# A change to a kernel

A Trainium2 kernel in raw Bass. Each change is traced through the code before it is run; then its result is given, and at the end why.

## The inputs

From the reference program:

~~~python
D_MODEL = 1024
BATCH = 1
SEQ = 512
DEPTH = 2
PLE_DIM = 256
MLA_HEADS = 8
MLA_NOPE = 64
MLA_ROPE = 32
MLA_V = 64
MLA_QK = MLA_NOPE + MLA_ROPE
MLA_Q_LORA = 384
MLA_KV_LORA = 128
ROPE_THETA = 10000.0
Q_BLOCK = 128
FNET_GROUPS = 4
GQA_Q_HEADS = 8
GQA_KV_HEADS = 2
GQA_GROUP = GQA_Q_HEADS // GQA_KV_HEADS
GQA_HEAD_DIM = 64
WINDOW = 128
WIN_BLOCK = 128
FFN_DIM = -(-8 * D_MODEL // (3 * 256)) * 256
RMS_EPS = 1e-6
IN_SPLITS = (MLA_Q_LORA, MLA_KV_LORA, MLA_ROPE,
             GQA_Q_HEADS * GQA_HEAD_DIM, GQA_KV_HEADS * GQA_HEAD_DIM, GQA_KV_HEADS * GQA_HEAD_DIM,
             D_MODEL, D_MODEL, D_MODEL)
IN_COLS = sum(IN_SPLITS)
HEAD_DIM = 64
A_HEADS = 8
B_HEADS = 4
DILATED_CONFIGS = ((128, 1), (512, 4), (2048, 16))
MAX_WINDOW = 2048
A_WIDTH = A_HEADS * HEAD_DIM
B_QK_WIDTH = B_HEADS * 2 * HEAD_DIM
B_V_WIDTH = B_HEADS * 2 * HEAD_DIM
ATTN_IN = 3 * A_WIDTH + 2 * B_QK_WIDTH + B_V_WIDTH
ATTN_OUT = A_WIDTH + B_V_WIDTH
LRU_WIDTH = D_MODEL
def setup_inputs(seed=0):
    out = dict(first_inputs(seed))
    for name, value in second_inputs(seed + 1).items():
        if name != "x":
            out[name + "_2"] = value
    return out
def setup_inputs(seed=0):
    import zlib
    import numpy as np
    out = dict(_drawn_inputs(seed))
    spreads = {}
    factors = {'mla_q_norm': 4.023,
     'gqa_sink': 5.316,
     'attn_norm_2': 6.695,
     'a_q_norm_2': 8.0,
     'a_k_norm_2': 8.0,
     'b_q_norm_2': 8.0,
     'b_k_norm_2': 8.0,
     'b_sub_norm_2': 8.0,
     'b_lam_q1_2': 7.848,
     'b_lam_k1_2': 8.0,
     'rec_norm_2': 8.0,
     'rec_conv_b_2': 5.307,
     'rec_gate_a_b_2': 58.297,
     'rec_gate_x_b_2': 56.971,
     'ffn_norm_2': 5.825,
     'ffn_conv_b_2': 8.0}
    for name, (base, spread) in spreads.items():
        noise = np.random.default_rng([zlib.crc32(name.encode()), seed]).standard_normal(out[name].shape)
        drawn = base * np.exp(spread * noise) if base else spread * noise
        out[name] = __import__('jax').numpy.asarray(drawn.astype(out[name].dtype))
    for name, factor in factors.items():
        out[name] = (out[name] * factor).astype(out[name].dtype)
    return out
~~~

## The kernel

This version passes the check below. Parts that the changes do not touch are left out, as marked.

~~~python
from contextlib import ExitStack
import numpy as np
import concourse.bass as bass
from concourse import mybir
P = 128
SEQ = 512
ST = SEQ // P
DM = 1024
DT = DM // P
LAYERS = 2
FFN1 = 2816
FT1 = FFN1 // P
FFN2 = 3 * DM
FT2 = FFN2 // P
MLA_H, MLA_QK, MLA_NOPE, MLA_ROPE, MLA_V = 8, 96, 64, 32, 64
# ... lines 16 to 19 left out
DIL_H, DIFF_H = 8, 4
# ... lines 21 to 27 left out
FGROUP = 256
# ... lines 29 to 45 left out
QK_CHUNKS, CHUNK_VB, CHUNK_VA = (0, 1, 3, 4), 2, 5
CHUNK_STEPS = 16
# ... lines 48 to 65 stand in the diff
AHEAD = 3
BANKS = 4
# ... lines 68 to 76 left out
    at, n = {}, 0
# ... lines 78 to 88 left out
        at[name] = n
# ... lines 90 to 158 left out
        self.kind, self.reps, self.units, self.tiles, self.per = kind, reps, units, tiles, per
# ... lines 160 to 164 left out
        self.out, self.l, self.proj, self.rope, self.qk, self.att = out, l, proj, rope, qk, att
        self.norm, self.taps, self.ahead, self.put_off = norm, taps, ahead, put_off
        self.late, self.res = False, res
        self.tables, self.halves, self.begun, self.cq, self.op_hi = None, False, False, None, 0
        self.rows, self.second = None, None
    def at(self, signal, k, r=0):
        return self.base.get(signal, 0) + r * self.per.get(signal, 0) + k
    def unit(self, j, r=0):
        return self.u0 + r * self.units + j
    def bank(self, k):
        if self.kind in HOSTS:
# ... lines 176 to 178 left out
        if self.kind in HOSTS:
# ... lines 180 to 187 left out
def plan():
    steps, count = [], {}
    at = [0, 0]
    def add(kind, reps=1, units=0, tiles=0, per=(), **opt):
        st = Stage(kind, reps, units, tiles, dict(per), u0=at[0], t0=at[1], base=dict(count), **opt)
# ... lines 193 to 208 left out
    def operand(src, dst, gain, n, stat, y=None, gy=None, t=0, made=None, ahead=None):
# ... lines 210 to 214 left out
        return add("operand", per=per, src=src, dst=dst, gain=gain, n=n, stat=stat, y=y, gy=gy, t=t, made=made,
                   ahead={k: early(v) if v >= AHEAD else v for k, v in (ahead or {}).items()})
# ... lines 217 to 243 left out
        host.att = add("carried", per=per, mode=mode, heads=groups, out=out, **opt)
# ... lines 245 to 282 left out
        bm.att.qk, heads.att = heads, bm.att
# ... lines 284 to 314 left out
    v.att = banded()
    v.res = residual("O2", DT, "ffn_norm_20")
    v.res.halves = True
# ... lines 318 to 338 left out
def build(nc, wall, wnyq, xin, pin, posi, posc, cols, consts, gmask, dft, dftc, dil, lamv, out_):
    with ExitStack() as ctx:
        KB = 1024
# ... lines 342 to 357 left out
        WRAW = place("WRAW", [P, SLOTS, BLOCKS * P])
        WLO = place("WLO", [P, SLOTS, BLOCKS * P], F32R, at=w_at)
        WHI = place("WHI", [P, SLOTS, BLOCKS * P], F32R)
# ... lines 361 to 363 left out
        RBX = place("RBX", [P, SEQ])
        CONST, ONES = place("CONST", [P, P + MLA_QK + 1]), place("ONES", [P, 1])
        IDENT, ROT, INVF = CONST[:, 0:P], CONST[:, P:P + MLA_QK], CONST[:, P + MLA_QK:P + MLA_QK + 1]
# ... lines 367 to 382 left out
        GQ = place("GQ", [P, 2], at=o_at + 16 * KB + 160)
# ... lines 384 to 387 left out
        def work(name, shape, at, dt=F32):
# ... lines 389 to 416 left out
        HQ, SGY = work("HQ", [P, 16, SEQ], 64), work("SGY", [P, 2, SEQ], 96)
# ... lines 418 to 431 left out
        ps = [ctx.enter_context(nc.psum_tensor(f"ps{b}", [P, SEQ], F32)) for b in range(8)]
# ... lines 433 to 436 left out
        wt_hi, wt_lo, first_lo = sem("wt_hi"), sem("wt_lo"), sem("first_lo")
# ... lines 438 to 444 left out
        S = {}
# ... lines 446 to 449 left out
        for st in STEPS:
            for name in st.per:
                sig(name)
        def repeat(e, st, body, peel=0):
# ... lines 454 to 463 left out
        def col(name, t=0):
            c = COL[name] + t
            return COLS[:, c:c + 1] if isinstance(c, int) else COLS[:, bass.ds(c, 1)]
# ... lines 467 to 474 left out
        def maps_of(st, q):
            return 1 if differential(st, pairs_of(st)[q][0]) else 2
        def singles(st):
            return DIFF_H * ST if st.mode == "banded" else 0
        def maps_before(st, q):
            return q + max(0, q - singles(st))
        def map_at(st, q, c):
            return maps_before(st, q) + c
        def copied(st, n):
            if st.mode != "banded" or n < singles(st):
                return "turned_copied", n + 1
            half_ = (n - singles(st)) // 2
            return ("second_copied", half_ + 1) if n % 2 else ("turned_copied", singles(st) + half_ + 1)
        def pair_of_map(st, n):
            one = singles(st)
            return n if n < one else one + (n - one) // 2
        def pairs_of(st):
            return [(g, t) for g in range(st.heads) for t in range(ST)]
        def probs_at(st, q, c=None):
            k = q % ring(st)
            A, s = (SG, 2 * k) if k < 2 else ((SGY, TM)[k - 2] if st.mode == "banded" else SGX, 0)
            return A[:, s:s + 2, :] if c is None else A[:, s + c, :]
        def carried(st):
            return st.kind == "carried"
# ... lines 499 to 502 left out
            return PT2[:, i, :] if i < 8 else QKV[:, i % 4, (i - 8) // 4 * SEQ:((i - 8) // 4 + 1) * SEQ]
# ... lines 504 to 532 stand in the diff
            return KH01[:, h, :] if h < 2 else KH23[:, h - 2, :] if h < 4 else KH47[:, h - 4, :]
        def key_tile(i):
# ... lines 535 to 547 left out
        def placed_at(f):
            return f % 4 + 4 * (f // 8) + 8 * (f // 4 % 2)
        def bias_at(g, c):
            return BT2[:, g if g < DIFF_H else 2 * (g % 2) + c, :]
        def qk_chunk(m):
            c = m // CHUNK_STEPS
            return QK_CHUNKS.index(c) if c in QK_CHUNKS else None
        def normed_at(i, s, n=1):
            c = QK_CHUNKS[i // 4]
            return QKV[:, s, c * SEQ + i % 4 * P:c * SEQ + (i % 4 + n) * P]
# ... lines 558 to 576 left out
        def _(sp):
            for h, u in ((None, 0), (0, None), (1, None), (2, None), (None, 1), (3, None), (4, None), (None, 2), (None, 3)):
# ... lines 579 to 581 left out
                else:
                    sp.dma_start(WRAW[:, u, :], wall[u]).then_inc(raw[u], 16)
# ... lines 584 to 597 left out
        def _(pe):
# ... lines 599 to 759 left out
            def mla_heads(st):
                hi, lo = pair["CQ"]
                k = 0
                for j in range(4):
                    weights(st.unit(j))
                    s = st.unit(j) % SLOTS
                    for c in range(2):
                        pe.wait_ge(bank_free[st.bank(k)], st.use(k))
                        for i in range(QT):
                            if k == 0:
                                pe.wait_ge(S["operand_ready"], st.op + i + 1)
# ... lines 771 to 777 left out
                pe.wait_ge(S["operand_ready"], st.op + QT + 1)
                vals = slice(MLA_H * MLA_NOPE, MLA_H * P)
                for i in range(ST):
# ... lines 781 to 789 left out
                    pe.matmul(o, hi[:, QT, at], WLO[:, s, vals], start=False, stop=True).then_inc(S["part_multiplied"] if i < ST - 1 else unit_used, 1)
# ... lines 791 to 821 left out
                    pe.wait_ge(S["exp_ready"], st.at("exp_ready", 0))
            def scores(st, q):
# ... lines 824 to 830 stand in the diff
                for c in range(2):
# ... lines 832 to 841 left out
            def turn(st, q):
                for c in range(2):
                    n = map_at(st, q, c)
                    if n >= 2:
                        name, count = copied(st, n - 2)
                        pe.wait_ge(S[name], st.at(name, count))
# ... lines 848 to 850 left out
            def turn_map(st, q, c):
                g, t = pairs_of(st)[q]
                a, b = spans(st.mode, t)
                n = map_at(st, q, c)
                if differential(st, g):
                    pe.wait_ge(S["maps_joined"], st.at("maps_joined", q + 1))
                else:
                    pe.wait_ge(S["probs_ready"], st.at("probs_ready", n - singles(st) + 1))
                for k in range(b - a):
                    cut = slice(k * P, (k + 1) * P)
                    mm = pe.transpose(turn_bank(st, n)[:, cut], probs_at(st, q, c)[:, cut], IDENT[:, :])
                mm.then_inc(S["probs_turned"], 1)
            def turn_free(st, use):
                if use in BEFORE:
                    name, count = turn_read(st, BEFORE[use])
                    pe.wait_ge(S[name], st.at(name, count))
            def value_products(st, q):
# ... lines 868 to 870 left out
                for c in range(maps_of(st, q)):
                    name, count = copied(st, m + c)
                    pe.wait_ge(S[name], st.at(name, count))
# ... lines 874 to 882 stand in the diff
                    for kt in range(a, b):
# ... lines 884 to 899 left out
            def branch_mla(st):
                att = st.att
                attention_ready(att)
                pe.wait_ge(S["operand_ready"], st.op + st.kt)
# ... lines 904 to 982 left out
            def opening_first(st):
                for i in range(DT + 5):
                    for j in range(3):
# ... lines 986 to 991 left out
                        if 1 <= t <= DT:
                            pe.wait_ge(S["operand_ready"], st.op + t)
# ... lines 994 to 1003 left out
            def opening_fast(st):
                for j in range(2):
                    opened(st, j)
                for i in range(DT):
                    pe.wait_ge(S["operand_ready"], st.op + i + 1)
# ... lines 1009 to 1018 left out
            def loop_h(st):
                def body(r):
                    if isinstance(r, int) and r == 0:
                        (opening_fast if st.kind == "conv_ffn" else opening_slow)(st)
# ... lines 1023 to 1026 left out
            def qkv(st):
                att = st.att
# ... lines 1029 to 1039 stand in the diff
                        out_spread(att, SPREAD[m])
                    if m in SCORED:
                        if SCORED[m] == 0:
                            attention_ready(att)
                        scores(att, SCORED[m])
                    for q in MULTIPLIED.get(m, ()):
# ... lines 1046 to 1053 left out
                alone(st, att, st.res)
            def rows_copied(st, c):
                for s in range(ST):
                    pe.wait_ge(bank_free[st.bank(4 * c + s)], st.use(4 * c + s) + 1)
# ... lines 1058 to 1084 stand in the diff
                at, u = slice(s * P, (s + 1) * P), st.unit(j) % SLOTS
                o, w = ps[st.bank(j // 4 * 4 + s)][:, :], slice(t % 2 * SEQ, (t % 2 + 1) * SEQ)
                pe.matmul(o, HH[:, t, at], WHI[:, u, w], start=t == 0, stop=False)
                pe.matmul(o, HH[:, t, at], WLO[:, u, w], start=False, stop=False)
            def rows_low(st, j, s, t):
                at, u = slice(s * P, (s + 1) * P), st.unit(j) % SLOTS
                return pe.matmul(ps[st.bank(j // 4 * 4 + s)][:, :], HL[:, t, at], WHI[:, u, t % 2 * SEQ:(t % 2 + 1) * SEQ],
# ... lines 1092 to 1102 left out
            def opening_rows(st):
                for t in range(DT - 2):
# ... lines 1105 to 1112 left out
                    pe.wait_ge(S["operand_ready"], st.op + t + 1)
# ... lines 1114 to 1119 left out
                pe.wait_ge(S["operand_ready"], st.op + DT)
                for s in range(ST):
# ... lines 1122 to 1130 stand in the diff
                    opened(st, j)
                for n in range(n0, n1):
                    i = (n + DIL_H // 2) % DT
                    pe.wait_ge(S["operand_ready"], st.op + n + 1)
                    mm = part(st, j, j, pair[st.src], i, n == 0, n == DT - 1)
                if n1 == DT:
                    mm.then_inc(unit_used, 1)
# ... lines 1138 to 1156 left out
            def ple_first(st):
                pe.wait_ge(S["operand_ready"], st.op + 2)
# ... lines 1159 to 1169 left out
            def recurrent(st):
                def gates(j, k0, n0):
                    weights(st.unit(j))
                    sl = st.unit(j) % SLOTS
                    for m in range(4):
                        pe.wait_ge(S["operand_ready"], st.at("operand_ready", n0 + m + 1))
# ... lines 1176 to 1198 left out
        def _(act):
# ... lines 1200 to 1249 left out
            def operand(st):
# ... lines 1251 to 1254 left out
                for i in range(st.n):
# ... lines 1256 to 1262 left out
                    scale = dict(scale=col(st.gain, i)) if st.gain else {}
# ... lines 1264 to 1431 left out
            def exponentials(st, q):
# ... lines 1433 to 1439 left out
                for c in range(2):
                    p = probs_at(st, q, c)
                    x, w_, scale = {"mla": (score_bank(st, q, c), w, MLA_QK ** -0.5), "gqa": (p, w + 1, 1.0)}.get(mode, (p, w, 1.0))
# ... lines 1443 to 1447 left out
            def turned_copy(st, q, c):
                g, t = pairs_of(st)[q]
                a, b = spans(st.mode, t)
                n, slots = map_at(st, q, c), 4 if carried(st) else TURNED
                if n >= slots:
                    act.wait_ge(S["pair_multiplied"], st.at("pair_multiplied", pair_of_map(st, n - slots) + 1))
                act.wait_ge(S["probs_turned"], st.at("probs_turned", n + 1))
                act.activation(turned_at(st, n)[:, 0:(b - a) * P], turn_bank(st, n)[:, 0:(b - a) * P], ACT.Copy).then_inc(S["turned_copied"], 1)
# ... lines 1456 to 1487 left out
            def swiglu(st):
                def body(r):
# ... lines 1490 to 1492 left out
                    for j in range(4):
# ... lines 1494 to 1496 left out
                        else:
                            act.wait_ge(S["product_ready"], st.at("product_ready", 1 + j // 2, r))
                            act.activation(tile_of(r * 2 + j // 2, F1H), TM[:, j // 2, :], ACT.Copy).then_inc(S["operand_hi_ready"], 1)
# ... lines 1500 to 1502 left out
            def ple_load(st):
                act.wait_ge(S["operand_ready"], st.op + DT)
                act.dma_start(PT_IN[:, :, :], pin[st.l].rearrange("t p s -> p t s")).then_inc(S["ple_loaded"], 16)
            def ple_in(st):
                act.wait_ge(S["ple_loaded"], st.made.at("ple_loaded", 16))
                for t in range(2):
                    act.activation(POH[:, t, :], PT_IN[:, t, :], ACT.Copy).then_inc(S["operand_hi_ready"], 1)
            def ple_first(st):
                split_of(st, 0)
                for m in range(4):
# ... lines 1513 to 1516 left out
                    act.activation(ple_at(st.t + m), ps[st.bank(m)][:, :], ACT.Copy).then_inc(bank_free[st.bank(m)], 1)
# ... lines 1518 to 1536 left out
            def tables2(st):
# ... lines 1538 to 1540 left out
                act.activation(LR[:, 1, :], LR[:, 0, :], ACT.Exp, scale=-1.0).then_inc(S["table_exps_ready"], 1)
            def qkv(st):
                att = st.att
                split_of(st, 1)
# ... lines 1545 to 1554 stand in the diff
                    j, s = divmod(m - 2, ST)
                    if j % 4 == 3 and qk_chunk(m - 2) is not None:
                        act.wait_ge(bank_free[st.bank(j - 3 + s)], st.use(j - 3 + s) + 1)
                        head_square(att, qk_chunk(m - 2), s)
                    if m - 2 in HEAD_DONE:
                        out_square(att, HEAD_DONE[m - 2])
                    if m - 1 in SPREAD:
                        out_hi(att, SPREAD[m - 1])
# ... lines 1563 to 1566 left out
                for k in range(ALONE, 32 + 4):
# ... lines 1568 to 1573 left out
                    if k in PAIR_DONE:
                        g = DIFF_H + PAIR_DONE[k]
                        act.wait_ge(S["pair_multiplied"], att.at("pair_multiplied", 4 * g + 4))
                        act.activation(O2H[:, out_tile(g), :], out_bank(att, g)[:, :], ACT.Copy).then_inc(S["operand_hi_ready"], 1)
            def rows_copy(st, c, s):
# ... lines 1579 to 1583 left out
                act.activation(QKV[:, s, c * SEQ:(c + 1) * SEQ], ps[st.bank(k)][:, :], ACT.Copy, scale=RC["X"][:, s:s + 1]).then_inc(bank_free[st.bank(k)], 1)
            def head_square(st, c, s):
# ... lines 1586 to 1588 left out
                act.activation(SQ[:, n % 2, :], normed_at(4 * c, s, 4), ACT.Square).then_inc(S["qk_square_ready"], 1)
# ... lines 1590 to 1596 stand in the diff
                act.wait_ge(S["group_copied"], st.at("group_copied", h + 1))
                act.activation(ACC[:, :], UB[h % 2][:, :], ACT.Square).then_inc(S["out_square_ready"], 1)
            def out_hi(st, h):
                act.wait_ge(S["out_scaled"], st.at("out_scaled", h + 1))
                act.activation(O2H[:, out_tile(h), :], UB[h % 2][:, :], ACT.Copy).then_inc(S["operand_hi_ready"], 1)
            def conv_tail(st, k, r, w, bias, taps):
                act.wait_ge(bank_free[st.bank(k)], st.use(k, r) + 1)
                act.activation(conv_ps[k][:, :], U[:, k, taps - 1:taps - 1 + SEQ], ACT.Identity, scale=w, bias=bias).then_inc(S["conv_begun"], 1)
            def conv_ffn(st):
                def body(r):
                    for j in range(4):
# ... lines 1608 to 1613 left out
                        else:
                            act.wait_ge(S["product_ready"], st.at("product_ready", 1 + j // 2, r))
                            act.activation(tile_of(r * 2 + j // 2, F2H), SG[:, j, :], ACT.Copy).then_inc(S["operand_hi_ready"], 1)
                repeat(act, st, body, 1)
            def recurrent(st):
                def conv_begun(t):
                    k = t if t < 4 else 9 + t
                    act.wait_ge(bank_free[st.bank(k)], st.use(k) + 1)
                    act.activation(conv_ps[t % 4][:, :], U[:, t % 4, 3:3 + SEQ], ACT.Identity, scale=col("rec_conv_w_20_3", t),
                                   bias=col("rec_conv_b_20", t)).then_inc(S["conv_begun"], 1)
                def conv_hi(t):
                    act.wait_ge(S["conv_tap_added"], st.at("conv_tap_added", 3 * t + 3))
                    act.activation(XRH[:, t, :], XR[:, t, :], ACT.Copy).then_inc(S["operand_hi_ready"], 1)
# ... lines 1627 to 1716 left out
        def _(dve):
# ... lines 1718 to 1725 left out
            def angles(st):
                n = 0
                def step(ins):
# ... lines 1729 to 1778 left out
                            dve.scalar_tensor_tensor(lo[:, t, :], x, col(st.gain, i - 1), h, ALU.mult, ALU.subtract).then_inc(S["operand_ready"], 1)
                        else:
                            dve.tensor_tensor(lo[:, t, :], x, h, ALU.subtract).then_inc(S["operand_ready"], 1)
# ... lines 1782 to 1802 left out
                    dve.tensor_tensor(lo, src, hi.bitcast(F32), ALU.subtract).then_inc(S["operand_ready"], 1)
                else:
                    dve.scalar_tensor_tensor(lo, src, gain, hi.bitcast(F32), ALU.mult, ALU.subtract).then_inc(S["operand_ready"], 1)
# ... lines 1806 to 1918 left out
            def scaled(st, k, r, dst, src=None, rb=None, const=None):
                src = ps[st.bank(k)][:, :] if src is None else src
                rb = RBX[:, :] if rb is None else rb
                if const is None:
                    ins = dve.tensor_tensor(dst, src, rb, ALU.mult)
                else:
                    ins = dve.scalar_tensor_tensor(dst, src, const, rb, ALU.mult, ALU.mult)
# ... lines 1926 to 1942 left out
            def proj(st):
# ... lines 1944 to 1947 left out
                for k in range(len(dst)):
# ... lines 1949 to 1960 left out
                    for kv in range(2):
                        for h in range(2):
                            copied = dve.tensor_tensor(K2[half(h), kv, :], ps[st.bank(k)][half(kv), :], RBX[half(h), :], ALU.mult)
# ... lines 1964 to 2010 left out
            def scores_read(st, q):
# ... lines 2012 to 2057 left out
            def second_copy(st, q):
                g, t = pairs_of(st)[q]
                a, b = spans(st.mode, t)
                n = map_at(st, q, 1)
                if n >= TURNED:
                    dve.wait_ge(S["pair_multiplied"], st.at("pair_multiplied", pair_of_map(st, n - TURNED) + 1))
                dve.wait_ge(S["probs_turned"], st.at("probs_turned", n + 1))
                dve.tensor_copy(turned_at(st, n)[:, 0:(b - a) * P], turn_bank(st, n)[:, 0:(b - a) * P]).then_inc(S["second_copied"], 1)
# ... lines 2066 to 2101 left out
            def ple_in(st):
                for t in range(2):
                    dve.wait_ge(S["operand_hi_ready"], st.at("operand_hi_ready", t + 1))
                    dve.tensor_tensor(POL[:, t, :], PT_IN[:, t, :], POH[:, t, :].bitcast(F32), ALU.subtract).then_inc(S["operand_ready"], 1)
# ... lines 2106 to 2115 left out
            def tables2(st):
# ... lines 2117 to 2121 left out
                dve.tensor_tensor(LS[:, 1:2], LE[:, 1:2], LE[:, 0:1], ALU.subtract).then_inc(S["tables_stepped"], 1)
                dve.wait_ge(S["tables_stepped"], st.at("tables_stepped", 3))
                dve.tensor_scalar(LS[:, 1:2], LS[:, 1:2], LAM_INIT, None, ALU.subtract).then_inc(S["tables_stepped"], 1)
                dve.memset(LS[:, 0:1], 1.0).then_inc(S["tables_stepped"], 1)
                dve.tensor_scalar(SUBG[:, :], col("b_sub_norm_20"), 1.0 - LAM_INIT, None, ALU.mult).then_inc(S["tables_stepped"], 1)
                dve.tensor_scalar(GQ[:, 0:1], col("a_q_norm_20"), HD ** -0.5, None, ALU.mult)
                dve.tensor_scalar(GQ[:, 1:2], col("b_q_norm_20"), HD ** -0.5, None, ALU.mult).then_inc(S["tables_stepped"], 1)
                a = COLS[:, COL["rec_a_param_20"]:COL["rec_a_param_20"] + DT]
                n = 0
                def step(ins):
# ... lines 2132 to 2144 left out
                step(dve.tensor_scalar(LR[:, 2, :], LR[:, 1, :], 1.0 / (2 * terms + 1), None, ALU.mult))
                for m in range(terms - 1, 0, -1):
                    step(dve.scalar_tensor_tensor(LR[:, 2, :], LR[:, 2, :], 1.0 / (2 * m + 1), LR[:, 1, :], ALU.add, ALU.mult))
                step(dve.tensor_scalar(LR[:, 2, :], LR[:, 2, :], 1.0, 2.0, ALU.add, ALU.mult))
                step(dve.tensor_tensor(LR[:, 2, :], LR[:, 2, :], LR[:, 0, :], ALU.mult))
                step(dve.tensor_tensor(LR[:, 3, :], LR[:, 3, :], LR[:, 2, :], ALU.add))
                step(dve.tensor_scalar(LR[:, 3, :], LR[:, 3, :], -0.5 * LRU_C, None, ALU.mult))
                b0 = COL["rec_gate_a_b_20"]
# ... lines 2153 to 2163 stand in the diff
                        out_scaled(att, SPREAD[m])
                    if m in SCORED:
                        scores_read(att, SCORED[m])
                    if m - 1 in HEAD_DONE:
                        out_copied(att, HEAD_DONE[m - 1])
                    if m - 2 in SPREAD:
                        h = SPREAD[m - 2]
                        remainder(att, (O2H[:, out_tile(h), :], O2L[:, out_tile(h), :]), UB[h % 2][:, :], h + 1, 0)
                    j, s = divmod(m - 3, ST)
                    if j % 4 == 3 and qk_chunk(m - 3) is not None:
                        head_sum(att, qk_chunk(m - 3), s)
# ... lines 2175 to 2185 stand in the diff
                    if k < 32:
                        scores_read(att, k)
                    if k <= 32:
                        inverses(att, k - 1)
# ... lines 2190 to 2195 stand in the diff
                dve.tensor_reduce(VQ[:, head_sums(4 * c, s)], SQ[:, n % 2, :].rearrange("p (a c) -> p a c", c=HD), AXX, ALU.add)\
                   .then_inc(S["qk_square_summed"], 1)
# ... lines 2198 to 2201 left out
            def normed(st, c, s):
                dve.wait_ge(S["qk_factors_ready"], st.at("qk_factors_ready", 2 * c + s // 2 + 1))
                v = normed_at(4 * c, s, 4).rearrange("p (a c) -> p a c", c=HD)
                f = FQ[:, head_sums(4 * c, s)].rearrange("p (a o) -> p a o", o=1).to_broadcast([P, 8, HD])
                dve.tensor_tensor(v, v, f, ALU.mult).then_inc(S["qk_normed"], 1)
# ... lines 2207 to 2213 stand in the diff
                dve.tensor_copy(UB[h % 2][:, :], out_bank(st, h)[:, :]).then_inc(S["group_copied"], 1)
            def out_mean(st, h):
                dve.wait_ge(S["out_squares_summed"], st.at("out_squares_summed", h + 1))
                dve.tensor_scalar(VAR[:, h * ST:(h + 1) * ST], ps[6][:, 0:ST], 1.0 / P, EPS, ALU.mult, ALU.add).then_inc(S["out_mean_ready"], 1)
            def out_scaled(st, h):
                dve.wait_ge(S["out_factors_spread"], st.at("out_factors_spread", h + 1))
                dve.scalar_tensor_tensor(UB[h % 2][:, :], UB[h % 2][:, :], SUBG[:, 0:1], ps[6][:, :], ALU.mult, ALU.mult)\
                   .then_inc(S["out_scaled"], 1)
# ... lines 2222 to 2249 left out
            def recurrent(st):
# ... lines 2251 to 2263 left out
                def gate_in(n):
                    j, k = ((4, 4), (10, 17), (12, 26), (13, 27), (14, 28), (15, 29), (16, 30), (17, 31))[n]
                    dve.wait_ge(unit_used, st.unit(j) + 1)
                    if n > 5:
                        dve.wait_ge(S["operand_ready"], st.at("operand_ready", DT + n - 3))
# ... lines 2269 to 2283 left out
                def product(n):
                    dve.wait_ge(S["scan_done"], st.at("scan_done", n + 1))
                    dve.wait_ge(S["gate_ready"], st.at("gate_ready", n + 1))
# ... lines 2287 to 2297 stand in the diff
                    channel(t)
                    if t:
# ... lines 2300 to 2319 left out
                conv_of(7)
                conv_lo(7)
# ... lines 2322 to 2332 stand in the diff
                rest(7)
                gate_in(3)
# ... lines 2335 to 2342 stand in the diff
                        gate_in(k + 1)
                    product(k)
# ... lines 2345 to 2355 left out
        def _(pool):
            def remainder_of(st, j, r=0):
                n = st.unit(j) + AHEAD
                if isinstance(r, int) and (n + r * st.units >= NU or n + r * st.units in EARLY):
                    return
                s = n % SLOTS
                pool.wait_ge(wt_hi, n + 1 + r * st.units)
                if isinstance(r, int) and n + r * st.units in FOLDS:
                    whole = WF[:, FOLDS[n + r * st.units] % FOLDED, :]
                else:
                    whole = WRAW[:, s, :]
                pool.tensor_tensor(WLO[:, s, :], whole, WHI[:, s, :].bitcast(F32), ALU.subtract).then_inc(wt_lo, 1)
# ... lines 2368 to 2372 left out
            def remainder_early(n):
                pool.wait_ge(wt_hi, n + 1)
                pool.tensor_tensor(WLO[:, n % SLOTS, :], WRAW[:, n % SLOTS, :], WHI[:, n % SLOTS, :].bitcast(F32), ALU.subtract)\
                    .then_inc(wt_lo, 1)
            def units(st):
                def body(r):
                    for j in range(st.units):
                        if st.kind == "recurrent" and j in SPLIT_BY_DVE:
                            continue
                        if st.kind == "recurrent" and j - 1 in SPLIT_BY_DVE:
                            pool.wait_ge(wt_lo, st.unit(j) + AHEAD - 1)
# ... lines 2384 to 2413 left out
            def bias_of(st, n):
                slope = -float(np.float32(2.0 ** (-8.0 * (n + 1) / (DIL_H + DIFF_H))))
                if n >= DIL_H:
                    pool.tensor_scalar(bias_at(n - DIL_H, 0), DIL[:, 2, :], slope, 1.0, ALU.mult, ALU.mult).then_inc(S["bias_ready"], 1)
                    return
                slot = bias_at(DIFF_H + n // 2, n % 2)
                pool.wait_ge(S["scores_read"], st.at("scores_read", (16, 32, 40, 48)[n // 2]))
                pool.tensor_scalar(slot, DIL[:, 0, :], slope, 1.0, ALU.mult, ALU.mult).then_inc(S["bias_scaled"], 1)
                pool.wait_ge(S["bias_scaled"], st.at("bias_scaled", n + 1))
                pool.tensor_tensor(slot, slot, DIL[:, 1, :], ALU.add).then_inc(S["bias_ready"], 1)
            def probs_scaled(st, q):
                g, t = pairs_of(st)[q]
                a, b = spans(st.mode, t)
                if differential(st, g):
                    p, s = probs_at(st, q, 0)[:, 0:(b - a) * P], 2 * (q % ring(st))
                    pool.wait_ge(S["lambda_applied"], st.at("lambda_applied", q + 1))
                    pool.tensor_scalar(p, p, RS[:, s:s + 1], 1.0, ALU.mult, ALU.mult).then_inc(S["probs_weighted"], 1)
                    return
                pool.wait_ge(S["inverse_ready"], st.at("inverse_ready", q + 1))
                for c in range(2):
                    p, s = probs_at(st, q, c)[:, 0:(b - a) * P], 2 * (q % ring(st)) + c
                    pool.tensor_scalar(p, p, RS[:, s:s + 1], 1.0, ALU.mult, ALU.mult).then_inc(S["probs_ready"], 1)
            def bias_pair(st, q):
                g, t = pairs_of(st)[q]
                if q >= ST:
                    pool.wait_ge(S["scores_read"], st.at("scores_read", 2 * (q - ST) + 2))
# ... lines 2440 to 2461 left out
            def branch_mla(st):
                att = st.att
                for q in range(att.heads * ST + DEPTH + 1):
                    r, part_ = divmod(q, 3)
                    if 1 <= q <= att.heads * ST:
                        probs_scaled(att, q - 1)
                    if r < DT - 2 and part_ != 1:
# ... lines 2469 to 2494 stand in the diff
                pool.wait_ge(S["qk_means_ready"], st.at("qk_means_ready", 2 * c + half_ + 1))
                at = head_sums(4 * c, 2 * half_, 2)
                pool.tensor_tensor(FQ[:, at], VQ[:, at], NEGH[:, :], ALU.pow).then_inc(S["qk_factors_ready"], 1)
            def out_factors(st, h):
                pool.wait_ge(S["out_mean_ready"], st.at("out_mean_ready", h + 1))
# ... lines 2500 to 2548 left out
def tables():
# ... lines 2550 to 2564 left out
    scale = np.where(half % 2 == 0, 1.0, -1.0) / np.sqrt(SEQ * FGROUP)
# ... lines 2566 to 2593 left out
~~~

## The check

Each version is built for the chip and then run in the instruction-level simulator with its race detector on. The run must end, and the outputs must be finite and agree with the reference within bounds. A version can fail by a data race, a semaphore race, a deadlock, NaN or inf, wrong values, a read of memory that it has not written, or a refusal by the build. The simulator fills memory that was never written with NaN and refuses most reads of bytes that still belong to an earlier tile.

## Change 1, to the kernel above

~~~diff
--- before.py
+++ after.py
@@ -48,18 +48,16 @@
 STEPS_QKV = 6 * CHUNK_STEPS
 def by_step(*firsts):
     return {step: n for n, step in enumerate(firsts)}
-QK_TURNED = by_step(24, 25, 26, 27, 40, 41, 42, 43, 73, 74, 75, 76, 89, 90, 91, 92)
-SCORED = by_step(27, 29, 32, 34, 37, 39, 42, 44, 47, 49, 52, 54, 57, 59, 62, 64, 77, 78, 80, 82, 85, 87, 89, 95)
-DIFF_TURNED = by_step(33, 35, 38, 39, 44, 45, 48, 50, 53, 55, 58, 60, 63, 65, 68, 70)
-MAP_TURNED = {step: (q, 0) for step, q in DIFF_TURNED.items()}
-MAP_TURNED |= {83: (16, 0), 84: (16, 1), 85: (17, 0), 86: (17, 1), 87: (18, 0), 88: (18, 1), 93: (19, 0), 94: (19, 1), 95: (20, 0)}
-MULTIPLIED = {52: (0, 1), 54: (2, 3), 56: (4, 5), 58: (6,), 59: (7,), 61: (8,), 62: (9,), 64: (10,), 66: (11,), 69: (12,), 71: (13,), 74: (14,), 76: (15,)}
-HEAD_DONE = by_step(54, 59, 66, 76)
-SUMMED, SPREAD = by_step(57, 62, 69, 79), by_step(61, 67, 72, 82)
-BIAS_MADE = {50: 0, 51: 1, 67: 2, 68: 3, 85: 4, 86: 5}
-ALONE = 24
-MULTIPLIED_ALONE = {24: (16, 17), 25: (18, 19), 27: (20, 21), 28: (22, 23), 30: (24, 25), 31: (26, 27), 33: (28, 29), 34: (30,), 35: (31,)}
-PAIR_DONE = {25: 0, 28: 1, 31: 2, 35: 3}
+QK_TURNED = {23: (0, 1), 24: (2, 3), 39: (4, 5), 41: (6, 7), 71: (8, 9), 72: (10, 11), 87: (12, 13), 89: (14, 15)}
+SCORED = by_step(25, 28, 30, 33, 35, 38, 40, 43, 45, 48, 50, 53, 55, 58, 60, 63, 74, 76, 78, 81, 83, 86, 88, 91, 93, 95)
+MAP_TURNED = {33: 0, 35: 1, 38: 2, 40: 3, 43: 4, 45: 5, 48: 6, 50: 7, 53: 8, 55: 9, 58: 10, 60: 11, 63: 12, 65: 13, 68: 14, 70: 15, 81: 16, 83: 17, 86: 18, 88: 19, 91: 20, 93: 21, 95: 22}
+MULTIPLIED = {53: (0, 1, 2, 3), 55: (4, 5), 58: (6, 7), 60: (8, 9), 63: (10, 11), 65: (12,), 68: (13,), 70: (14,), 72: (15,)}
+HEAD_DONE = by_step(53, 58, 63, 72)
+SUMMED, SPREAD = by_step(57, 62, 67, 76), by_step(61, 66, 71, 79)
+BIAS_MADE = {48: 0, 50: 1, 66: 2, 68: 3, 84: 4, 85: 5, 93: 6, 94: 7}
+ALONE = 26
+MULTIPLIED_ALONE = {26: (16, 17), 27: (18, 19), 29: (20, 21), 30: (22, 23), 31: (24, 25), 32: (26, 27), 34: (28, 29), 35: (30, 31)}
+PAIR_DONE = {27: 0, 30: 1, 32: 2, 35: 3}
 SLOTS = 4
 SPLIT_BY_DVE = (11, 12, 14, 15)
 BLOCKS = 8
@@ -504,29 +502,47 @@
         def turn_bank(st, n):
             if carried(st):
                 return turn_ps[n % 2]
-            return ps[3] if n % 2 and pair_of_map(st, n) >= ALONE - 4 else ps[6]
+            q = pair_of_map(st, n)
+            if q < singles(st) or n % 2 == 0:
+                return ps[6]
+            return ps[7] if q < ALONE - 3 else ps[3]
         def score_bank(st, q, c):
             return ps[4 + c] if carried(st) or q <= ALONE or q % 2 == 0 else ps[1 + c]
         def out_bank(st, g):
             return ps[st.made.heads_bank()] if carried(st) else ps[7]
         def out_tile(g):
             return DIL_H // 2 + g if g < DIFF_H else g - DIFF_H
+        def tile_bank(i):
+            return ps[(4 if 8 <= i < 12 else 6) + i % 2]
         def previous_turn():
-            order, before = [], {}
+            order, before = ([], []), {}
             for m in range(CHUNK_STEPS, STEPS_QKV):
-                for kind, table in (("tile", QK_TURNED), ("map", MAP_TURNED), ("sum", SUMMED), ("spread", SPREAD)):
-                    if m in table:
-                        order.append((kind, table[m]))
-            order += [("map", (q, 0)) for q in range(ALONE - 3, 32)]
-            for a, b in zip(order, order[1:]):
-                before[b] = a
+                for i in QK_TURNED.get(m, ()):
+                    if not 8 <= i < 12:
+                        order[i % 2].append(("tile", i))
+                if m in MAP_TURNED:
+                    q = MAP_TURNED[m]
+                    for c in range(1 if q < DIFF_H * ST else 2):
+                        order[c].append(("map", (q, c)))
+                if m in SUMMED:
+                    order[0].append(("sum", SUMMED[m]))
+                if m in SPREAD:
+                    order[0].append(("spread", SPREAD[m]))
+                order[1].extend(("out", q // ST) for q in MULTIPLIED.get(m, ()) if q % ST == 0)
+            order[0].extend(("map", (q, 0)) for q in range(ALONE - 3, 32))
+            order[1].append(("out", DIFF_H))
+            for uses in order:
+                for a, b in zip(uses, uses[1:]):
+                    before[b] = a
             return before
         BEFORE = previous_turn()
         def turn_read(st, use):
             kind, n = use
             if kind == "map":
                 return copied(st, map_at(st, *n))
-            return {"tile": "qk_placed", "sum": "out_mean_ready", "spread": "out_scaled"}[kind], n + 1
+            if kind == "tile":
+                return "qk_placed", n // 2 * 2 + 2
+            return {"sum": "out_mean_ready", "spread": "out_scaled", "out": "group_copied"}[kind], n + 1
         def query_hi(h):
             return (QH0, QH1)[h][:, :] if h < 2 else QH23[:, h - 2, :] if h < 4 else QH47[:, h - 4, :]
         def key_hi(h):
@@ -824,7 +840,7 @@
                 g, t = pairs_of(st)[q]
                 a, b = spans(st.mode, t)
                 if st.mode == "banded" and t == 0:
-                    i = 2 * g + 1
+                    i = 11 if g == DIFF_H else 2 * g + 1
                     pe.wait_ge(S["qk_placed"], st.at("qk_placed", i + 1))
                 if q:
                     pe.wait_ge(*scores_free(st, q))
@@ -874,9 +890,9 @@
                 if t == 0:
                     if carried(st):
                         pe.wait_ge(bank_free[st.made.heads_bank()], st.made.heads_use(g))
-                    elif 0 < g <= DIFF_H:
-                        pe.wait_ge(S["group_copied"], st.at("group_copied", g))
-                    elif g:
+                    elif g <= DIFF_H:
+                        turn_free(st, ("out", g))
+                    else:
                         pe.wait_ge(S["operand_ready"], st.at("operand_ready", g))
                 at = slice(t * P, (t + 1) * P)
                 if differential(st, g):
@@ -1029,11 +1045,13 @@
                 opening_rows(st)
                 for m in range(CHUNK_STEPS, STEPS_QKV):
                     j, s = divmod(m, ST)
-                    if m in QK_TURNED:
-                        turn_qk(att, QK_TURNED[m])
+                    for i in QK_TURNED.get(m, ()):
+                        turn_qk(att, i)
                     if m in MAP_TURNED:
-                        turn_free(att, ("map", MAP_TURNED[m]))
-                        turn_map(att, *MAP_TURNED[m])
+                        q = MAP_TURNED[m]
+                        for c in range(maps_of(att, q)):
+                            turn_free(att, ("map", (q, c)))
+                            turn_map(att, q, c)
                     if m in SUMMED:
                         out_sums(att, SUMMED[m])
                     if m in SPREAD:
@@ -1058,27 +1076,28 @@
             def alone(st, att, res):
                 scores(att, ALONE)
                 rows_copied(st, CHUNK_VA)
-                turn_map(att, ALONE - 4, 1)
                 for k in range(ALONE, 32 + 4):
                     if ALONE < k < 32:
                         scores(att, k)
                     if k < 32 + 3:
                         turn_free(att, ("map", (k - 3, 0)))
                         turn_map(att, k - 3, 0)
-                        name, count = copied(att, map_at(att, k - 4, 1))
-                        pe.wait_ge(S[name], att.at(name, count))
+                        if k > ALONE:
+                            name, count = copied(att, map_at(att, k - 4, 1))
+                            pe.wait_ge(S[name], att.at(name, count))
                         turn_map(att, k - 3, 1)
+                    if k == 28:
+                        half_tile(res, 0, 0, 2)
+                    if k == 31:
+                        half_tile(res, 0, 2, 4)
+                    if k == 33:
+                        pe.wait_ge(S["scores_read"], att.at("scores_read", 64))
+                        half_tile(res, 1, 0, 4)
+                    if k == 35:
+                        half_tile(res, 2, 0, 2)
                     for q in MULTIPLIED_ALONE.get(k, ()):
                         value_products(att, q)
-                    if k == 26:
-                        half_tile(res, 0, 0, 2)
-                    if k == 29:
-                        half_tile(res, 0, 2, 4)
-                    if k == 32:
-                        pe.wait_ge(S["scores_read"], att.at("scores_read", 64))
-                        half_tile(res, 1, 0, 4)
-                    if k in (33, 34):
-                        half_tile(res, 2, 2 * (k - 33), 2 * (k - 33) + 2)
+                half_tile(res, 2, 2, 4)
                 pe.wait_ge(S["second_copied"], att.at("second_copied", 16))
                 half_tile(res, 3, 0, 4)
             def rows_high(st, j, s, t):
@@ -1122,9 +1141,13 @@
                     rows_done(st, 3, s, rows_of(st, 3, s, (DT - 2, DT - 1)))
             def turn_qk(st, i):
                 turn_free(st, ("tile", i))
+                if i == 8:
+                    pe.wait_ge(S["scores_read"], st.at("scores_read", 2 * DIFF_H * ST))
+                if i == 10:
+                    pe.wait_ge(S["qk_placed"], st.at("qk_placed", 10))
                 pe.wait_ge(S["qk_normed"], st.at("qk_normed", i // 4 * 4 + 4))
                 for s in range(ST):
-                    mm = pe.transpose(ps[6][:, s * P:(s + 1) * P], normed_at(i, s), IDENT[:, :])
+                    mm = pe.transpose(tile_bank(i)[:, s * P:(s + 1) * P], normed_at(i, s), IDENT[:, :])
                 mm.then_inc(S["qk_turned"], 1)
             def half_tile(st, j, n0, n1):
                 if n0 == 0:
@@ -1545,10 +1568,10 @@
                 split_of(st, 2)
                 act.wait_ge(S["factors_ready"], st.norm.at("factors_ready", 1))
                 for m in range(CHUNK_STEPS - ST + 1, STEPS_QKV + 1):
-                    if QK_TURNED.get(m, 1) % 2 == 0:
-                        placed_copy(att, QK_TURNED[m])
-                    if MAP_TURNED.get(m, (0, 1))[1] == 0:
-                        turned_copy(att, *MAP_TURNED[m])
+                    if m in MAP_TURNED:
+                        turned_copy(att, MAP_TURNED[m], 0)
+                    for i in QK_TURNED.get(m, ())[:1]:
+                        placed_copy(att, i)
                     j, s = divmod(m - 1, ST)
                     if j % 4 == 3:
                         rows_copy(st, j // 4, s)
@@ -1590,7 +1613,7 @@
             def placed_copy(st, i):
                 f = QK_TILES[i]
                 act.wait_ge(S["qk_turned"], st.at("qk_turned", i + 1))
-                act.activation(HQ[:, placed_at(f), :], ps[6][:, :], ACT.Copy, scale=GQ[:, f // 8:f // 8 + 1]).then_inc(S["qk_placed"], 1)
+                act.activation(HQ[:, placed_at(f), :], tile_bank(i)[:, :], ACT.Copy, scale=GQ[:, f // 8:f // 8 + 1]).then_inc(S["qk_placed"], 1)
             def out_square(st, h):
                 if h:
                     act.wait_ge(S["out_squares_summed"], st.at("out_squares_summed", h))
@@ -2153,11 +2176,12 @@
                 step(dve.tensor_scalar(LR[:, 4:6, :].rearrange("p g n -> p (g n)"), COLS[:, b0:b0 + 2 * DT], 0.5, None, ALU.mult))
             def qkv(st):
                 att = st.att
+                weights_lo(st, 2)
                 for m in range(CHUNK_STEPS - 1, STEPS_QKV):
-                    if QK_TURNED.get(m, 0) % 2:
-                        placed_copy(att, QK_TURNED[m])
-                    if MAP_TURNED.get(m, (0, 0))[1]:
-                        second_copy(att, MAP_TURNED[m][0])
+                    for i in QK_TURNED.get(m, ())[1:]:
+                        placed_copy(att, i)
+                    if MAP_TURNED.get(m, 0) >= singles(att):
+                        second_copy(att, MAP_TURNED[m])
                     if m in SUMMED:
                         out_mean(att, SUMMED[m])
                     if m in SPREAD:
@@ -2175,11 +2199,13 @@
                     j, s = divmod(m - 8, ST)
                     if j % 4 == 3 and qk_chunk(m - 8) is not None:
                         normed(att, qk_chunk(m - 8), s)
+                    if m % ST == 0:
+                        weights_lo(st, m // ST - 1)
                     if m - 2 in SCORED:
                         inverses(att, SCORED[m - 2])
                     if m - 4 in SCORED and SCORED[m - 4] < singles(att):
                         maps_joined(att, SCORED[m - 4])
-                second_copy(att, ALONE - 4)
+                weights_lo(st, st.units - 1)
                 for k in range(ALONE, 32 + 5):
                     if ALONE < k < 32 + 4:
                         second_copy(att, k - 4)
@@ -2190,6 +2216,11 @@
                     if k - 1 in PAIR_DONE:
                         g = DIFF_H + PAIR_DONE[k - 1]
                         remainder(att, (O2H[:, out_tile(g), :], O2L[:, out_tile(g), :]), out_bank(att, g)[:, :], g + 1, 0)
+            def weights_lo(st, j):
+                n = st.unit(j) + AHEAD
+                dve.wait_ge(wt_lo, n - 1)
+                dve.wait_ge(wt_hi, n + 1)
+                dve.tensor_tensor(WLO[:, n % SLOTS, :], WRAW[:, n % SLOTS, :], WHI[:, n % SLOTS, :].bitcast(F32), ALU.subtract).then_inc(wt_lo, 1)
             def head_sum(st, c, s):
                 n, half_ = 4 * c + s, s // 2
                 dve.wait_ge(S["qk_square_ready"], st.at("qk_square_ready", n + 1))
@@ -2207,7 +2238,7 @@
             def placed_copy(st, i):
                 f = QK_TILES[i]
                 dve.wait_ge(S["qk_turned"], st.at("qk_turned", i + 1))
-                dve.tensor_scalar(HQ[:, placed_at(f), :], ps[6][:, :], col(f"{'ab'[f // 8]}_k_norm_20"), None, ALU.mult)\
+                dve.tensor_scalar(HQ[:, placed_at(f), :], tile_bank(i)[:, :], col(f"{'ab'[f // 8]}_k_norm_20"), None, ALU.mult)\
                    .then_inc(S["qk_placed"], 1)
             def out_copied(st, h):
                 dve.wait_ge(S["pair_multiplied"], st.at("pair_multiplied", 4 * h + 4))
@@ -2287,11 +2318,6 @@
                     dve.tensor_tensor(gate_at(n), gate_at(n), RT[:, n, :], ALU.mult).then_inc(S["product_ready"], 1)
                 def out_lo(n):
                     remainder(st, (ROH[:, n, :], ROL[:, n, :]), gate_at(n), DT + n + 1, 0)
-                def weights_lo(j):
-                    n = st.unit(j) + AHEAD
-                    dve.wait_ge(wt_lo, n - 1)
-                    dve.wait_ge(wt_hi, n + 1)
-                    dve.tensor_tensor(WLO[:, n % SLOTS, :], WRAW[:, n % SLOTS, :], WHI[:, n % SLOTS, :].bitcast(F32), ALU.subtract).then_inc(wt_lo, 1)
                 dve.wait_ge(S["factor_rows_ready"], st.at("factor_rows_ready", 0))
                 dve.wait_ge(S["zeros_set"], st.at("zeros_set", 0))
                 for t in range(4):
@@ -2322,11 +2348,11 @@
                 gate_in(1)
                 for k in range(4):
                     scan(k)
-                weights_lo(11)
+                weights_lo(st, 11)
                 for k in range(4, DT):
                     gated(k)
                 rest(4)
-                weights_lo(12)
+                weights_lo(st, 12)
                 rest(5)
                 gate_in(2)
                 rest(6)
@@ -2335,8 +2361,8 @@
                 for k in range(4, DT):
                     scan(k)
                     if k == 5:
-                        weights_lo(14)
-                weights_lo(15)
+                        weights_lo(st, 14)
+                weights_lo(st, 15)
                 gate_in(4)
                 for k in range(DT):
                     if 3 < k < DT - 1:
@@ -2469,26 +2495,20 @@
                         remainder_of(st, 2 * r + part_ // 2)
             def qkv(st):
                 att = st.att
-                for j in range(3):
-                    remainder_of(st, j)
                 for h in range(DIFF_H):
                     bias_of(att, DIL_H + h)
                 for m in range(CHUNK_STEPS - 1, STEPS_QKV):
-                    if m - 3 in SCORED:
-                        probs_scaled(att, SCORED[m - 3])
+                    if m - 2 in SCORED:
+                        probs_scaled(att, SCORED[m - 2])
                     if m in BIAS_MADE:
                         bias_of(att, BIAS_MADE[m])
                     if m in SUMMED:
                         out_factors(att, SUMMED[m])
                     if m % 2 == 0 and m % CHUNK_STEPS < 4 and qk_chunk(m - CHUNK_STEPS) is not None:
                         head_factors(att, qk_chunk(m - CHUNK_STEPS), m % CHUNK_STEPS // 2)
-                    if m % ST == ST - 1:
-                        remainder_of(st, m // ST)
-                probs_scaled(att, ALONE - 1)
-                for k in range(ALONE, 32):
-                    if k < ALONE + 2:
-                        bias_of(att, 6 + k - ALONE)
-                    if k == 29:
+                for k in range(ALONE - 1, 32):
+                    if k == 30:
+                        pool.wait_ge(wt_lo, att.ahead - 1)
                         remainder_early(att.ahead)
                     probs_scaled(att, k)
             def head_factors(st, c, half_):
~~~

### Trace

1. The hunks, in order.
 - Tables: `QK_TURNED` becomes step -> pair of tiles. `SCORED`, `MAP_TURNED`, `MULTIPLIED`, `HEAD_DONE`, `SUMMED`, `SPREAD`, `BIAS_MADE` get new steps. `ALONE` goes from 24 to 26.
 - `turn_bank`, `tile_bank`, `previous_turn`, `turn_read`: turns spread over ps[6], ps[7], ps[3]; tiles 8 to 11 go to ps[4]/ps[5]; there are two chains of earlier uses.
 - `scores`: group 4 waits for `qk_placed` 12.
 - `value_products`: `group_copied` is reached through `turn_free(("out", g))`.
 - PE `qkv`: two tiles and one or two maps per step.
 - `alone`: reordered turns, half tiles and products.
 - `turn_qk`: new waits on `scores_read` and `qk_placed`, and the new bank.
 - ACT `qkv`: map copy first, then the even tile's `placed_copy`, which reads `tile_bank(i)`.
 - DVE `qkv`: odd `placed_copy` and `second_copy` at the top of the step; `weights_lo` added, on WLO and `wt_lo`.
 - DVE `weights_lo` and `placed_copy`: the former lifted out of `recurrent`, the latter with the new bank.
 - Pool `qkv`: `remainder_of` removed, probabilities one step earlier, `remainder_early` at k=30.

2. Bank chains for the tiles. Tiles 0 and 1 go to ps[6] and ps[7] at m=23. Tiles 2 and 3 follow at m=24, each preceded in its chain by a tile whose `turn_read` is `n // 2 * 2 + 2` = 2. ACT increments `qk_placed` for the even tile and DVE for the odd one. Can a count of 2 be met by anything but tiles 0 and 1? Tile 2 is not turned before that wait passes, so no. Map 0 at 33 follows tile 2 and waits for 4; map 3 at 40 follows tile 4 and waits for 6; map 4 at 43 follows tile 6 and waits for 8. Each pair closes before a later one begins.

3. Tiles 8 to 11 use ps[4] and ps[5], the score banks. `SCORED` places q=15 at 63 and q=16 at 74. Tile 8 waits `scores_read` for 2*4*4 = 32, which covers pairs 0 to 15. Tile 10 waits `qk_placed` 10. Score 16 has g=4 and t=0, so `i = 11` and it waits for 12. The reuse is closed from both sides by these lines.

4. The ps[7] chain also holds group outputs. `MULTIPLIED[53]` does group 0 whole, and DVE copies it at m=54 through `HEAD_DONE` at m-1. Group 1 at 55 waits `group_copied` 1; group 2 at 60 waits for 2, copied at DVE step 59; group 3 at 65 waits for 3, copied at 64. The first map on ps[7], (16, 1) at m=81, comes after `("out", 3)` and waits for 4, copied at 73. These waits all follow their producers.

5. The low parts move from Pool to DVE. For unit n, `weights_lo` waits `wt_lo` >= n-1 and `wt_hi` >= n+1, with n = unit(j)+3. Before the loop j=2 is done; m=16 gives j=3, m=92 gives j=22, and after the loop comes `st.units - 1`, which is 23 for 24 units. Nothing in the new `qkv` does j=0 or j=1. The old Pool loop called both, though `remainder_of` returns for a unit in `EARLY`, and the members of `EARLY` are left out. If j=1 is not among them, `weights_lo(st, 2)` never passes. The printed lines do not settle this, so nothing rests on it.

6. Timing of the first tile pair against the normalisation. The PE line in `turn_qk` is `pe.wait_ge(S["qk_normed"], st.at("qk_normed", i // 4 * 4 + 4))`. For i=0 and i=1 the count is 4. `normed` increments `qk_normed` once per call, and is called once for each s of a chunk, from this DVE block:
 `j, s = divmod(m - 8, ST)` / `if j % 4 == 3 and qk_chunk(m - 8) is not None:` / `normed(...)`.
 For chunk 0 the calls fall at m-8 = 12, 13, 14, 15, which are DVE steps m = 20, 21, 22, 23. The fourth increment therefore comes from step 23.

7. Does DVE reach that fourth call? The new body of the DVE loop opens with `for i in QK_TURNED.get(m, ())[1:]:` / `placed_copy(att, i)`. At m=23 the entry is (0, 1), so DVE issues `placed_copy(att, 1)` first. Its wait is `dve.wait_ge(S["qk_turned"], st.at("qk_turned", 2))`. The block with `normed` stands further down in the same body, after the `head_sum` block. In DVE's stream, then, the wait for `qk_turned` 2 precedes the fourth `qk_normed` increment.

8. Can PE raise `qk_turned` to 2 without it? PE at m=23 calls `turn_qk(att, 0)`, whose wait for `qk_normed` 4 stands before its transposes; at that point DVE has made at most 3. `turn_qk` for tile 0 never increments `qk_turned`, and tile 1 stands behind it in PE's stream. The overview page of the Trainium skill states that each engine has its own instruction stream and synchronizes with the others only through semaphores. DVE's wait blocks its own later instructions, and no other printed line increments `qk_normed` or `qk_turned`. This is a cycle: DVE waits for PE's tile 1, and PE waits for DVE's normalisation of s=3.

9. Is the base value of either semaphore a way out? `st.at` adds the stage's base, and both the waits and the increments count from the same base, so the shortage of one remains. Is the old schedule free of this? There tile 0 was turned at 24, and tile 1 was placed by DVE at m=25, after step 23 had run `normed` for s=3. The old margin of two steps is gone.

10. The other pairs. Chunk 1 has its last normalisation at 31+8 = 39, and tiles 4 and 5 are at 39. Chunk 3 ends at 63+8 = 71, with tiles 8 and 9 at 71. Chunk 4 ends at 79+8 = 87, with tiles 12 and 13 at 87. The same inversion occurs at all four, so it is not an accident of the first step. The second pair of each chunk comes one or two steps later and would be clear of it.

11. Remaining places, briefly. `placed_copy` reads one PSUM tensor and writes SBUF on either engine, which the PSUM page of the Trainium skill allows for VectorE and ScalarE. `weights_lo` has two SBUF inputs over the full 128 partitions, so both start in the same quadrant. Pool's `remainder_early` waits `wt_lo` for `att.ahead - 1`, the count left by `weights_lo(23)` if `att.ahead` is unit 24+3. In `alone`, map (23, 1) is turned into ps[3] after `rows_copied`. None of these can fail earlier than step 23.

12. Weighing. The possible shortage in step 5 depends on lines left out and would also be a hang. The cycle of steps 6 to 8 depends only on printed lines and holds on every schedule, because it follows from the order in two instruction streams. No wrong data is needed for it and it is met near the start of the attention schedule. The forecast is that the run stops at m=23, with PE waiting on `qk_normed` and DVE waiting on `qk_turned`.

Verdict before the run: it deadlocks (chance of passing: 3 in 100).

### Result

The version deadlocked.

~~~text
DeadlockException: Deadlock detected!
simulate(): machine quiescent with 61 timeline(s) still parked — deadlock:
  core 0 I-14060: parked on SemWait { wait: SyncWait { sync_type: semaphore, id: 205, ant_name: Some("qk_turned"), wait_mode: sem_ge_imm, wait_value: Some(1), wait_reg: None }, receive_overhead_ns: 8 }
  core 0 I-17645: parked on SemWait { wait: SyncWait { sync_type: semaphore, id: 205, ant_name: Some("qk_turned"), wait_mode: sem_ge_imm, wait_value: Some(2), wait_reg: None }, receive_overhead_ns: 7 }
[cut]
~~~

## Trying a fix

Steps 6 to 8 found this; step 10 extends it. In the cut message, `qk_turned` 2 matches DVE's `placed_copy(att, 1)` and 1 ACT's `placed_copy(att, 0)`. Normalising one step earlier repairs every pair; moving only the copy leaves `out_scaled` blocking `normed` at m=71.

~~~diff
--- before.py
+++ after.py
@@ -2197,7 +2197,7 @@
                     if j % 4 == 3 and qk_chunk(m - 3) is not None:
                         head_sum(att, qk_chunk(m - 3), s)
-                    j, s = divmod(m - 8, ST)
-                    if j % 4 == 3 and qk_chunk(m - 8) is not None:
-                        normed(att, qk_chunk(m - 8), s)
+                    j, s = divmod(m - 7, ST)
+                    if j % 4 == 3 and qk_chunk(m - 7) is not None:
+                        normed(att, qk_chunk(m - 7), s)
                     if m % ST == 0:
                         weights_lo(st, m // ST - 1)
~~~

The fourth `normed` of each chunk now falls at DVE steps 22, 38, 70 and 86, before the tile waits at 23, 39, 71 and 87. Its factors come from Pool steps 18, 34, 66 and 82, while the third call runs at 21, 37, 69 and 85, so no new cycle appears. The count of 16 calls stays. Left-out ring and weight lines could still hide a later fault in the new bank schedule. Chance of passing: 80 in 100.

The patched version failed with a data race.

~~~text
RaceCondition: Single-core race (core 0)
WRITE(RBX_62) without proper synchronization with prior op READ(RBX_62) which is DVE instruction #1386, but this WRITE is only synchronized with DVE instructions through #1384.
Prior Instruction I-17955 : DVE TensorTensor wait:S[operand_hi_ready]>=161 out=[dt.float32r@O2L_161_set+2048:[[4096, 128], [1, 512]]] in=[dt.float32@RBX_62_set:[[512, 128], [1, 512]], dt.float32@O2H_160_set+2048:[[4096, 128], [1, 512]]] op=AluOpType.subtract  update:S[operand_ready]++1
Current Instruction I-17959 : DVE TensorCopy wait:S[pair_multiplied]>=76 out=[dt.float32@RBX_62_set:[[512, 128], [1, 512]]] in=[dt.float32@ps7_set:[[512, 128], [1, 512]]]  update:S[group_copied]++1
~~~

### A second try, on top of the first

The first fault is gone; its patch exposed another the deadlock hid. Offset 2048 in `O2L` is tile 4, group 0: I-17955 is its `remainder`, reading `UB[0]`, the message's `RBX`. I-17959 is `out_copied` of group 2, writing the same buffer. `SPREAD` 61 puts that read at step 63. `MULTIPLIED[63]` and `HEAD_DONE` 63, set by the change, put the write at 64, against 67 before. Its only wait, `pair_multiplied`, is raised by PE after products that do not need this remainder, so program order alone separates the two DVE instructions. A repair that keeps the buffer has to wait for the completed read. `operand_ready` counts it: groups 0 to 3 give counts 1 to 4, so group h needs h - 1. Group 3 reuses `UB[1]` after group 1 and takes the same wait.

~~~diff
--- before.py
+++ after.py
@@ -2242,4 +2242,6 @@
                    .then_inc(S["qk_placed"], 1)
             def out_copied(st, h):
+                if h > 1:
+                    dve.wait_ge(S["operand_ready"], st.at("operand_ready", h - 1))
                 dve.wait_ge(S["pair_multiplied"], st.at("pair_multiplied", 4 * h + 4))
                 dve.tensor_copy(UB[h % 2][:, :], out_bank(st, h)[:, :]).then_inc(S["group_copied"], 1)
~~~

Both awaited increments stand earlier in DVE's own stream: `remainder` at 63 before the copy at 64, and at 68 before the copy at 73. The wait therefore adds no cycle. That remainder itself waits for ACT's high copy, so ACT's read of the buffer is covered too. The count matches the one `value_products` uses for later groups. The main risk is another reuse in the unexercised second half, where left-out waits cannot be checked. Chance of passing: 77 in 100.

The patched version passed the check.

The pass confirms both hunks together; no run tested the second alone, and the patched version was not run on a chip. It cures both faults: each awaited event now precedes its use. Nothing the change set out to do is given up. For group 3 the new wait adds nothing: `normed` at DVE step 70 follows `remainder` of group 1 at 68, and PE waits for it at 71, before `pair_multiplied` 16 at 72. No further place shows.

## Why change 1 failed

In one engine's stream, a wait must not stand before an instruction that the awaited event depends on, even through another engine. The Trainium skill's overview gives the ground: engines have separate streams and meet only through semaphores. Before the change, DVE placed tile 1 at 25, two steps after the last `normed` of its chunk. A chip would hang likewise (not run).

The second rule: an engine instruction that does not itself read a buffer may overwrite it only after a wait or an explicit drain that covers its last read, on the same engine too. Before the change an unrelated count gave that cover. q=13 was scored at 59, so `maps_joined` 14 came at DVE step 63, after `remainder` of group 0. PE waited for it at 65, before it finished pair 11 at 66, and DVE copied group 2 at 67.

Now q=14 is joined at 64, too late for the products at 63. The counts that PE waits for by then, such as `maps_joined` 13 from step 59, precede the read.

The trace in hindsight. The forecast of a deadlock was right, and steps 6 to 8 decided it. The recount of step 10 holds: 31, 63 and 79 plus 8 give 39, 71 and 87. Step 5 left open a shortage of `wt_lo` through the unseen `EARLY`; the patched version keeps those lines and passes, so it does not arise. Step 11's "if `att.ahead` is unit 24+3" rested on left-out lines. Step 4 checked the group outputs for their PSUM bank alone; the reuse of `UB` by `out_copied` was not examined, and there the second fault lay.

To carry over. When a schedule table is moved earlier, compare each consumer's step with the producer's lagged step, and where they coincide on one engine check which comes first in the loop body. Then check each reused buffer for a wait that covers its last read, since an unrelated wait may have given it by chance.
